# A change to a kernel

A Trainium2 kernel in raw Bass. Each change is traced through the code before it is run; then its result is given, and at the end why.

## The inputs

From the reference program:

~~~python
D_MODEL = 1024
BATCH = 1
SEQ = 512
DEPTH = 2
DEC_BATCH = 8
DEC_SEQ = 8
PAST_LEN = 1024
PAGE_SIZE = 128
CONV_W = 4
RMS_EPS = 1e-6
L2_EPS = 1e-6
N_BRANCH = 3
D_RNN = D_MODEL // 2
LRU_BLOCKS = 8
LRU_BS = D_RNN // LRU_BLOCKS
LRU_C = 8.0
NSA_HEADS = 8
NSA_HD = 64
NSA_KV = 2
NSA_REP = NSA_HEADS // NSA_KV
NSA_WIDTH = NSA_HEADS * NSA_HD
CMP_BLOCK = 32
SLC_BLOCK = 64
N_SEL = 16
WINDOW = 512
Q_BLOCK = 128
ROT_DIM = NSA_HD // 4
ROPE_THETA = 500000.0
DN_HEADS = 4
DN_HD = 128
DN_WIDTH = DN_HEADS * DN_HD
DN_CHUNK = 64
SPLIT_SIZES = (D_RNN, D_RNN, NSA_WIDTH, 2 * N_BRANCH * NSA_KV * NSA_HD, NSA_WIDTH, N_BRANCH * NSA_HEADS,
               3 * DN_WIDTH, DN_WIDTH, DN_HEADS, DN_HEADS, N_BRANCH * D_MODEL)
IN_COLS = (2 * D_RNN + 2 * NSA_WIDTH + 2 * N_BRANCH * NSA_KV * NSA_HD + N_BRANCH * NSA_HEADS
           + 4 * DN_WIDTH + 2 * DN_HEADS + N_BRANCH * D_MODEL)
kernel_name = 'hybrid_rglru_nsa_gdn_step'
~~~

The reference program's inputs, by name, type and shape:

~~~text
x_prompt: float32 [1, 512, 1024]
x_sample: float32 [8, 8, 1024]
cache_nsa_kv: float32 [2, 80, 128, 4, 2, 64]
page_table: int32 [8, 8]
state_nsa_win: float32 [2, 8, 512, 2, 2, 64]
state_lru_h: float32 [2, 8, 512]
state_lru_conv: float32 [2, 8, 3, 512]
state_dn_S: float32 [2, 8, 4, 128, 128]
state_dn_conv: float32 [2, 8, 3, 1536]
norm_gain: float32 [2, 1024]
w_in: float32 [2, 1024, 7968]
lru_conv_w: float32 [2, 4, 512]
lru_conv_b: float32 [2, 512]
lru_wa: float32 [2, 8, 64, 64]
lru_ba: float32 [2, 512]
lru_wx: float32 [2, 8, 64, 64]
lru_bx: float32 [2, 512]
lru_lambda: float32 [2, 512]
nsa_q_norm: float32 [2, 64]
nsa_k_norm: float32 [2, 3, 64]
dn_conv_w: float32 [2, 4, 1536]
dn_A_log: float32 [2, 4]
dn_dt_bias: float32 [2, 4]
dn_o_norm: float32 [2, 128]
w_lru_out: float32 [2, 512, 1024]
w_nsa_out: float32 [2, 512, 1024]
w_dn_out: float32 [2, 512, 1024]
w_out: float32 [2, 1024, 1024]
~~~

## The kernel

This version passes the check below. Parts that the changes do not touch are left out, as marked.

~~~python
from contextlib import ExitStack
import numpy as np
import concourse.bass as bass
from concourse import mybir
F32 = mybir.dt.float32
I32 = mybir.dt.int32
ALU = mybir.AluOpType
ACT = mybir.ActivationFunctionType
AX = mybir.AxisListType
P = 128
D_MODEL, SEQ, DEPTH, DEC_BATCH, DEC_SEQ = 1024, 512, 2, 8, 8
PAST_LEN, PAGE, N_PHYS = 1024, 128, 80
CONV_W, D_RNN, LRU_BLOCKS, LRU_BS = 4, 512, 8, 64
HEADS, HD, KV, REP = 8, 64, 2, 4
CMP, SLC, WINDOW = 32, 64, 512
DN_H, DN_D, DN_W, CHUNK = 4, 128, 512, 128
NBR = 3
ROT, THETA = 16, 500000.0
RMS_EPS = L2_EPS = 1e-6
NEG = -1e30
T_S = DEC_BATCH * DEC_SEQ
T = SEQ + T_S
HALF = T // 2
KT_M = D_MODEL // P
TILES = [(t, min(P, T - t)) for t in range(0, T, P)]
NTILE = len(TILES)
PAGES = PAST_LEN // PAGE
NPB = PAST_LEN // CMP
NCB = SEQ // CMP
NSEL = PAST_LEN // SLC
HIST = CONV_W - 1
S_EXT = HIST + DEC_SEQ
EXT = HIST + SEQ + DEC_BATCH * S_EXT
SIZES = (D_RNN, D_RNN, HEADS * HD, 6 * KV * HD, HEADS * HD, NBR * HEADS, 3 * DN_W, DN_W, DN_H, DN_H, NBR * D_MODEL)
(C_LX, C_LZ, C_Q, C_KV, C_NZ, C_NG, C_DQKV, C_DZ, C_DA, C_DB, C_MG) = (sum(SIZES[:i]) for i in range(len(SIZES)))
NG = NBR * HEADS
NSM = NG + 2 * DN_H
GW = 256
GT = GW // P
def layout(parts):
    at, n = {}, 0
    for name, size in parts:
        at[name] = (n, size)
        n += size
    return at, n
PAR, NPAR = layout([("gain", 8), ("lconv", 16), ("lcb", 4), ("ba", 4), ("bx", 4), ("lam", 4), ("dconv", 48),
                    ("qn", 1), ("kn", 3), ("on", 1)])
CON, NCON = layout([
# ... lines 49 to 54 left out
def constants():
# ... lines 56 to 64 left out
    pos = np.concatenate([np.arange(SEQ), np.tile(PAST_LEN + np.arange(DEC_SEQ), DEC_BATCH)]).astype(np.float32)
# ... lines 66 to 99 left out
EXTN = 3
X0, DC0, QK0, V0, TMP0 = 0, 4608, 11520, 15552, 17344
NARENA = 28224
GRP = 2
A_HEAD = {"x": (X0, 8 * T), "sq": (TMP0, 8 * T), "rstd": (TMP0 + 8 * T, T), "wsm": (26668, 8 * NSM), "prow": (26924, P),
          "lrow": (13824, D_RNN), "drow": (14336, 3 * DN_W), "dhist": (16128, 12 * DEC_BATCH * HIST),
          "dext": (X0, EXTN * EXT), "rowl": (27052, D_RNN), "rowh": (27052 + D_RNN, D_RNN)}
A_LRU = {"ext": (TMP0, 4 * EXT), "u": (19756, 4 * T), "a": (22060, 4 * T), "b": (24364, 4 * T), "t": (QK0, 4 * T),
         "h": (13824, 4 * T)}
A_TMP, NTMP = layout([("XY", GRP * 2 * DN_W), ("B", GRP * DN_W), ("W", GRP * DN_W), ("E", GRP * DN_W), ("bR", GRP * DN_W)])
A_TMP = {n: (TMP0 + at, size) for n, (at, size) in A_TMP.items()}
A_DN = {"c": (DC0, 12 * T), "sq": (TMP0, 8 * T), "kbv": (23488, GRP * 2 * DN_W), "kq": (25536, GRP * 2 * DN_W), "Sa": (27584, DN_W),
        "Sb": (X0 + 32 * P, DN_W), "S0": (X0, 32 * P), "rowd": (23488, 3 * DN_W)}
assert A_TMP["bR"][0] >= TMP0 + 8 * T and TMP0 + NTMP <= A_DN["kbv"][0]
A_NSA = {"qk": (QK0, 7 * T), "v": (V0, 3 * T + 64), "rs": (TMP0, 7 * T), "ktok": (DC0, NTILE * 6 * P), "qb": (TMP0, DEC_BATCH * 64),
         "s": (17856, 1088 + 576), "kt": (19520, PAST_LEN), "kw": (20544, WINDOW), "m": (21376, 8 * T)}
PAGE_AT = [[X0 + 4 * P * k for k in range(PAGES)], [25984 + 4 * P * k for k in range(4)] + [QK0 + 4 * P * k for k in range(4)]]
WIN_AT = [10048, DC0]
A_Z, NZ = layout([("vcb", KV * HD), ("ckv", 2 * 2 * P), ("cpT", P), ("orow", P), ("cp", NPB), ("kcT", NPB),
# ... lines 119 to 121 left out
DN_GROUPS = [(0, 1), (2, 3), (4,)]
N_UNIT = 4 * 2 * HEADS
PRING = 8
def unit(u):
    return u // 16, u // 8 % 2, u // 4 % 2, u % 4
TURNS = [(grp, kb) for grp in range(N_UNIT // 4) for kb in range(grp // 4 + 1)]
TURN_AT = {4 * grp + 5 + kb: j for j, (grp, kb) in enumerate(TURNS)}
VALUE_AT = {at + 2: j for at, j in TURN_AT.items()}
N_SLOT = max(VALUE_AT) + 1
def turns_through(grp):
    return sum(1 for g, _ in TURNS if g < grp)
def out_slot(qt):
    return max(at for at, j in VALUE_AT.items() if TURNS[j][0] // 4 == qt) + 1
def turned(j):
    return ("a_ca", "a_cd")[j % 2], j // 2 + 1
UNITS = ([("sm", 0, h, "V") for h in range(2)]
# ... lines 138 to 142 left out
FIRST = {}
for _i, _u in enumerate(UNITS):
    FIRST.setdefault(_u[:2], _i)
N_ALL = len(UNITS)
U_LX, U_LZ, U_DC, U_Q, U_KV, U_NZ, U_DZ = (FIRST[(k, 0)] for k in ("lx", "lz", "dc", "q", "kv", "nz", "dz"))
U_MG0, U_MG2, U_MG1, U_WO = FIRST[("mg", 0)], FIRST[("mg", 16)], FIRST[("mg", 8)], FIRST[("wo", 0)]
RING, OWR = 2, 2
SLOTS = ([(kind, c) for kind, n in (("lx", 4), ("lz", 4), ("dc", 12), ("q", 4), ("kv", 6), ("nz", 4), ("dz", 4)) for c in range(0, n, GT)]
         + [("mg", 8 * br + j) for br in (0, 2, 1) for j in range(0, 8, GT)] + [("wo", c) for c in range(0, 8, GT)])
SLOT_OF = {(kind, c + t): (g, t) for g, (kind, c) in enumerate(SLOTS) for t in range(GT)}
OW_OF = {8 * br + j: (4 * i + j // GT, j % GT) for i, br in enumerate((0, 2, 1)) for j in range(8)}
PARTS = [4 if kind in ("q", "nz") else 1 for kind, _ in SLOTS]
def last_use(kind, c):
    return FIRST[(kind, c + GT - 1)] + (3 if kind in ("mg", "ow") else 2)
def taken(n, who):
    return sum(1 for _, _, _, w in UNITS[:n] if w == who)
def landed(g):
    return 16 * sum(n for j, n in enumerate(PARTS[:g + 1]) if j % RING == g % RING)
def ow_landed(o):
    return 16 * sum(2 if m >= 8 else 1 for m in range(o + 1) if m % OWR == o % OWR)
def first_col(kind, c):
    return {"lx": C_LX, "lz": C_LZ, "dc": C_DQKV, "dz": C_DZ, "kv": C_KV, "mg": C_MG}[kind] + c * P
def spread(total, n, i):
    return total * (i + 1) // n - total * i // n
SQ = {"dn": 8, "o": 16, "qk": 20}
MS = {"dn": 1, "o": 9, "qk": 13}
LN = {"dn": 0, "o": 8, "qk": 12}
RS = {"dn": 2, "o": 3, "qk": 4}
def chained(eng, done):
    n = [0]
    def link(ins):
        n[0] += 1
        ins.then_inc(done, 1)
        eng.wait_ge(done, n[0])
    return link
KV_OUT = 16 * (1 + 2 * (NTILE - 1) + 1 + DEC_BATCH)
LO_OUT = 16 * 6
LAYER_SEMS = """
par_in lrow_in w_in0 w_in1 ow_in0 ow_in1 par_t sq_ok ms_ok rstd_ok h_ok pj pa pv lam_ok lh_t u_ok lgp
lg at_ok lt_ok lq_ok lru_ok lc_ok lc_in lo_t lo_ok gt_t gt_ok gs_ok nq_y nq_sw nq_r qk_ok kt_t kt_e vc_mm
c_ok c_s c_m c_e c_t c_c c_pv c_n a_s a_m a_p a_r a_n a_t a_ca a_cd a_v z_o
gq_t qb_ok ch_in0 ch_in1 s_pl s_pe s_kt s_ke s_t1 s_t2 s_t3 s_e1 s_e2 s_e3 s_sc s_pv s_cm s_ce
s_cn s_im s_wc s_m s_mw s_wm s_sm s_p s_pw s_tr s_tb s_ta s_mix s_or s_ot s_z dr_in dh_t
conv_ok silu_ok dc_ok sp_abs sp_exp gb_ok n_ok s0_in p_z p_y p_g p_e p_x p_s p_d p_k p_b i_w
i_wm i_x i_xm f_mm f_u f_v f_w m_mm u_mm f_m q_w q_s q_n q_oe b_gl b_pe b_so b_vt
b_vn b_vm b_sn dn_ok mg_ok v_chain a_chain done small_in ln_ok xs_in
""".split()
def hybrid_trunk(nc, dram, out):
    ctx = ExitStack()
    with ctx:
        def sb(name, shape, dt=F32):
            return ctx.enter_context(nc.sbuf_tensor(name, shape, dt))
        con = sb("con", [P, NCON])
        hT = sb("hT", [P, KT_M, T])
        zs = sb("zs", [P, 12, T])
# ... lines 198 to 208 left out
        h0 = sb("h0", [P, 4, DEC_BATCH])
        sm8 = sb("sm8", [P, 12, 8])
        spb = sb("spb", [P, 6, 20])
        g4 = sb("g4", [P, NTILE, DN_H])
        lamn = sb("lamn", [P, 2, 4])
        kcp = sb("kcp", [P, KV, NCB])
        pgt = sb("pgt", [1, DEC_BATCH * PAGES], I32)
        PS = ctx.enter_context(nc.psum_tensor("PS", [P, 8, 512], F32))
        s = {n: ctx.enter_context(nc.semaphore(n)) for n in LAYER_SEMS
                               + ["con_in", "pg_in", "x_in", "x_t", "x_e", "zero", "go", "y_out", "kv_out", "lo_out", "b_out", "xs_out"]}
        xs = nc.dram_tensor("xs", [P, KT_M * T], F32, kind="Internal").ap()
        def C(name, n=None, rows=P, k=0):
            at, size = CON[name]
            n = size if n is None else n
            return con[0:rows, at + k * n:at + (k + 1) * n]
        def prm(name, k=0):
            at = PAR[name][0] + k
            return par[:, at:at + 1]
        def area(where, name, off=0):
            at, size = where[name]
            return arena[:, off + at:off + at + size]
        def zarea(name):
            at, size = A_Z[name]
            return arena[:, Z0 + at:Z0 + at + size]
# ... lines 233 to 252 left out
        KT = area(A_NSA, "kt")
        KW = area(A_NSA, "kw")
# ... lines 255 to 257 left out
        def page(b2, k):
            return arena[:, PAGE_AT[b2][k]:PAGE_AT[b2][k] + 4 * P]
# ... lines 260 to 272 left out
        def xy(li, n, k):
            at = XY0 + li * 2 * DN_W + k * DN_H * n
            return arena[0:n, at:at + DN_H * n].rearrange("p (h n) -> p h n", h=DN_H)
        def xy_new(li, n, sz):
            at, size = XY0 + li * 2 * DN_W, DN_H * n
            return arena[0:n, at:at + 2 * (size + sz)].rearrange("p (x c) -> p x c", x=2)[:, :, 0:size]\
                .rearrange("p x (a c) -> p x a c", c=2 * sz)[:, :, :, 0:sz]
        def blocks(ap, sz, second):
            return ap.rearrange("p (a c) -> p a c", c=2 * sz)[:, :, second * sz:(second + 1) * sz]
# ... lines 282 to 293 left out
        def w_and_q(h, b):
            a, q = wT0 + h * T_S + b * DEC_SEQ, dc0 + h * T + SEQ + b * DEC_SEQ
            return arena[:, a:a + 2 * (q - a)].rearrange("p (x c) -> p x c", x=2)[:, :, 0:DEC_SEQ]
# ... lines 297 to 299 left out
        def halves(ap):
            return ap.rearrange("p (a t) -> p a t", a=2)
        def pair(b):
            return PS[:, b:b + 2, 0:HALF]
        def bank4(b, n=P, rows=P):
            return PS[0:rows, b, 0:4 * P].rearrange("p (h n) -> p h n", h=4)[:, :, 0:n]
        def two_banks(b, rows=P):
            return PS[0:rows, b:b + 2, :].rearrange("p b (h n) -> p (b h) n", h=2)
        def bc(ap, n):
            return ap.unsqueeze(2).to_broadcast([ap.shape[0], ap.shape[1], n])
        def rep(ap, n):
            return ap.unsqueeze(1).to_broadcast([ap.shape[0], n, ap.shape[1]])
        def at_layer(name, l):
            return dram[name][bass.ds(l, 1)]
# ... lines 314 to 316 left out
        def hh(ap, h):
            return ap[:, h * HALF:(h + 1) * HALF]
        block = ctx.enter_context(nc.Block())
        @block.sync
        def _(sp):
            sp.dma_start(con[:], dram["con"]).then_inc(s["con_in"], 16)
            for k, (t, n) in enumerate(TILES):
                src = dram["x_prompt"][0, t:t + n, :] if t < SEQ else dram["x_sample"].rearrange("b t c -> (b t) c")
                sp.dma_start(stage[0:n, k * D_MODEL:(k + 1) * D_MODEL], src).then_inc(s["x_in"], 16)
            sp.dma_start(pgt[:], dram["page_table"].rearrange("b n -> (b n)").unsqueeze(0)).then_inc(s["pg_in"], 16)
            sp.wait_ge(s["pg_in"], 16)
            sp.wait_ge(s["zero"], 2)
            sp.wait_ge(s["x_e"], 10)
            with sp.Fori(0, DEPTH) as l:
                def rows(name, k, src):
                    at, n = PAR[name]
                    sp.dma_start(prow[at + k:at + k + src.shape[0], 0:src.shape[1]], src).then_inc(s["par_in"], 16)
                def vec(name, n):
                    return at_layer(name, l).rearrange("a (j p) -> (a j) p", p=n)
                def mat(name):
                    return at_layer(name, l).rearrange("a w (c p) -> (a w c) p", p=P)
# ... lines 338 to 352 left out
                for k, name in enumerate(("dn_A_log", "dn_dt_bias")):
                    sp.dma_start(dnp[:, k * DN_H:(k + 1) * DN_H], at_layer(name, l).to_broadcast([P, DN_H]))\
                        .then_inc(s["small_in"], 16)
                for k, name in enumerate(("lru_wa", "lru_wx")):
                    for odd in range(2):
                        src = at_layer(name, l).rearrange("a (c o) i d -> (a o) i c d", o=2)[odd]
                        sp.dma_start(wab[odd * HD:(odd + 1) * HD, k, :, odd * HD:(odd + 1) * HD], src)\
                            .then_inc(s["small_in"], 16)
                sp.dma_start(lrow[0:24, :], at_layer("state_lru_conv", l).rearrange("a b k c -> (a b k) c"))\
                    .then_inc(s["lrow_in"], 16)
# ... lines 363 to 366 left out
                w_out = at_layer("w_out", l).rearrange("a (j p) c -> p (a j) c", p=P)
                sp.dma_start(wsm[:, :, 0:NG], w_in[:, :, C_NG:C_NG + NG]).then_inc(s["small_in"], 16)
                sp.dma_start(wsm[:, :, NG:NSM], w_in[:, :, C_DA:C_DA + 2 * DN_H]).then_inc(s["small_in"], 16)
                pages = dram["cache_nsa_kv"].rearrange("l n p k g d -> (l n) p (k g d)")
                wins = at_layer("state_nsa_win", l).rearrange("a b (k p) w g d -> (a b) p k (w g d)", p=P)
                def weights(g):
                    kind, c = SLOTS[g]
                    slot = ring[:, g % RING]
                    if g >= RING:
                        sp.wait_ge(s["pj"], last_use(*SLOTS[g - RING]))
                    if kind in ("q", "nz"):
                        base = C_Q if kind == "q" else C_NZ
                        for t in range(GT):
                            for kvh in range(KV):
                                col = base + kvh * REP * HD + (c + t) * HD
                                sp.dma_start(slot[:, :, t * P + kvh * HD:t * P + (kvh + 1) * HD],
                                             w_in[:, :, col:col + HD]).then_inc(ring_in[g % RING], 16)
                    elif kind == "wo":
                        sp.dma_start(slot, w_out[:, :, c * P:c * P + GW]).then_inc(ring_in[g % RING], 16)
                    else:
                        col = first_col(kind, c)
                        sp.dma_start(slot, w_in[:, :, col:col + GW]).then_inc(ring_in[g % RING], 16)
                def out_weights(o):
                    br, jj = (0, 2, 1)[o // 4], o % 4
                    dst = owr[:, o % OWR]
                    if o >= OWR:
                        sp.wait_ge(s["pj"], last_use("ow", 8 * (0, 2, 1)[(o - OWR) // 4] + GT * ((o - OWR) % 4)))
                    name = ("w_lru_out", "w_nsa_out", "w_dn_out")[br]
                    if br == 1:
                        for kvh in range(KV):
                            src = at_layer(name, l).rearrange("a (g r d) n -> (a g) d r n", g=KV, r=REP)[kvh]
                            sp.dma_start(dst[kvh * HD:(kvh + 1) * HD], src[:, :, jj * GW:(jj + 1) * GW])\
                                .then_inc(ow_in[o % OWR], 16)
                    else:
                        src = at_layer(name, l).rearrange("a (k p) n -> p (a k) n", p=P)
                        sp.dma_start(dst, src[:, :, jj * GW:(jj + 1) * GW]).then_inc(ow_in[o % OWR], 16)
                def cached(b, k0, k1):
                    for k in range(k0, k1):
                        at_page = sp.value_load(pgt[0:1, b * PAGES + k:b * PAGES + k + 1], min_val=0, max_val=N_PHYS - 1)
                        src = pages[bass.ds(sp.snap(at_page + l * N_PHYS), 1)]
                        sp.dma_start(page(b % 2, k), src.rearrange("a p c -> (a p) c")).then_inc((s["ch_in0"], s["ch_in1"])[b % 2], 16)
                def window(b):
                    sp.dma_start(win[b % 2], wins[b]).then_inc((s["ch_in0"], s["ch_in1"])[b % 2], 16)
                weights(0)
                weights(1)
                sp.wait_ge(s["h_ok"], KT_M)
                sp.dma_start(xs, xT.rearrange("p c t -> p (c t)")).then_inc(s["xs_out"], 16)
                for g in range(2, 12):
                    weights(g)
                sp.wait_ge(s["dc_ok"], 1)
                sp.wait_ge(s["conv_ok"], 12)
                for b in range(DEC_BATCH):
                    sp.dma_start(S0[:, b], at_layer("state_dn_S", l).rearrange("a b h d e -> (a b) d h e")[b])\
                        .then_inc(s["s0_in"], 16)
                for g in range(12, 19):
                    weights(g)
                out_weights(0)
                out_weights(1)
                weights(19)
                weights(20)
                sp.wait_ge(s["b_out"], l * 32 + 32)
                sp.wait_ge(s["dn_ok"], 1)
                cached(0, 0, PAGES)
                window(0)
                cached(1, 0, 4)
                for g in (21, 22):
                    weights(g)
                    out_weights(g - 19)
                weights(23)
                weights(24)
                sp.wait_ge(s["kv_out"], l * KV_OUT + KV_OUT)
                sp.wait_ge(s["z_o"], 4)
                sp.wait_ge(s["qb_ok"], 3)
                cached(1, 4, PAGES)
                window(1)
                for b in range(2, DEC_BATCH):
                    sp.wait_ge(s["s_pv"], b - 1)
                    cached(b, 0, PAGES)
                    window(b)
                sp.wait_ge(s["s_pv"], DEC_BATCH)
                sp.wait_ge(s["xs_out"], l * 16 + 16)
                sp.dma_start(xT.rearrange("p c t -> p (c t)"), xs).then_inc(s["xs_in"], 16)
                out_weights(4)
                out_weights(5)
                for g in range(25, 31):
                    weights(g)
                    out_weights(g - 19)
                for g in range(31, len(SLOTS)):
                    weights(g)
                sp.wait_ge(s["done"], 4)
                for name in LAYER_SEMS:
                    sp.sem_clear(s[name])
                sp.sem_inc(s["go"], 1)
        @block.gpsimd
        def _(pool):
            pool.memset(wab[:], 0.0).then_inc(s["zero"], 1)
            pool.memset(gtok[:], 0.0).then_inc(s["zero"], 1)
            with pool.Fori(0, DEPTH) as l:
                def out_l(name):
                    return out[name][bass.ds(l, 1)]
                pool.dma_start(out_l("win_sample")[:, :, 0:WINDOW - DEC_SEQ].rearrange("a b w k g d -> (a b) (w k g d)"),
                               at_layer("state_nsa_win", l)[:, :, DEC_SEQ:].rearrange("a b w k g d -> (a b) (w k g d)"))\
                    .then_inc(s["kv_out"], 16)
                pool.wait_ge(s["lo_ok"], 2)
                for name, r0, n in (("lru_conv_prompt", 0, 3), ("lru_conv_sample", 3, 24)):
                    pool.dma_start(out_l(name).rearrange("a b k c -> (a b k) c"),
                                   rowl[r0:r0 + n].rearrange("p c n -> p (c n)")).then_inc(s["lo_out"], 16)
                for name, r0, n in (("lru_h_prompt", 0, 1), ("lru_h_sample", 1, 8)):
                    pool.dma_start(out_l(name).rearrange("a b c -> (a b) c"),
                                   rowh[r0:r0 + n].rearrange("p c n -> p (c n)")).then_inc(s["lo_out"], 16)
                pool.wait_ge(s["lo_ok"], 3)
                for name, r0, n in (("dn_conv_prompt", 0, 3), ("dn_conv_sample", 3, 24)):
                    pool.dma_start(out_l(name).rearrange("a b k c -> (a b k) c"), rowd[r0:r0 + n]).then_inc(s["lo_out"], 16)
                pool.wait_ge(s["gs_ok"], 2)
                pool.wait_ge(s["dc_ok"], 1)
                def beta_rows(k):
                    n = TILES[k][1]
                    R = C("R" if k < 4 else "Rs", P)[0:n, 0:n]
                    for h in range(DN_H):
                        at = NG + DN_H + h
                        ins = nc.gpsimd.tensor_scalar(tmp["bR"][0:n, k % GRP, h, 0:n], R, gtok[0:n, k, at:at + 1], None, ALU.mult)
                    ins.then_inc(s["p_z"], 1)
                def unit_xy(k):
                    n = TILES[k][1]
                    at = XY0 + k % GRP * 2 * DN_W
                    nc.gpsimd.tensor_copy(arena[0:n, at:at + 2 * DN_H * n].rearrange("p (h n) -> p h n", n=n),
                                          rep(ident[0:n, 0:n], 2 * DN_H)).then_inc(s["p_y"], 1)
# ... lines 494 to 498 left out
                for k in (2, 3, 4):
# ... lines 500 to 504 left out
                    unit_xy(k)
                pool.dma_start(out_l("dn_S_prompt").rearrange("a b h d e -> d (a b h) e"), states[4]).then_inc(s["b_out"], 16)
                pool.wait_ge(s["p_e"], NTILE)
                pool.wait_ge(s["b_pe"], 1)
                for h in range(DN_H):
                    nc.gpsimd.tensor_tensor(S0[:, :, h], S0[:, :, h], bc(tmp["E"][:, 0, h, DEC_SEQ - 1:T_S:DEC_SEQ], P), ALU.mult)\
                        .then_inc(s["b_gl"], 1)
                pool.wait_ge(s["b_sn"], DN_H)
                pool.dma_start(out_l("dn_S_sample").rearrange("a b h d e -> d (a b h) e"),
                               S0.rearrange("p b h e -> p (b h) e")).then_inc(s["b_out"], 16)
                for k, (t, n) in enumerate(TILES):
                    pool.wait_ge(s["kt_e"], k + 1)
                    if t < SEQ:
                        dst = out_l("kv_prompt").rearrange("a b t k g d -> (a b t) (k g d)")
                        pool.dma_start(dst[t:t + n], ktok[0:n, k, 0:4 * P]).then_inc(s["kv_out"], 16)
                        dst = out_l("win_prompt").rearrange("a b t k g d -> (a b t) (k g d)")
                        pool.dma_start(dst[t:t + n], ktok[0:n, k, 4 * P:6 * P]).then_inc(s["kv_out"], 16)
                    else:
                        dst = out_l("kv_sample").rearrange("a b t k g d -> (a b t) (k g d)")
                        pool.dma_start(dst, ktok[0:n, k, 0:4 * P]).then_inc(s["kv_out"], 16)
                        dst = out_l("win_sample").rearrange("a b w k g d -> (a b) w (k g d)")
                        for b in range(DEC_BATCH):
                            pool.dma_start(dst[b, WINDOW - DEC_SEQ:], ktok[b * DEC_SEQ:(b + 1) * DEC_SEQ, k, 4 * P:6 * P])\
                                .then_inc(s["kv_out"], 16)
                pool.wait_ge(s["kv_out"], l * KV_OUT + KV_OUT)
                pool.wait_ge(s["lo_out"], l * LO_OUT + LO_OUT)
                pool.wait_ge(s["b_out"], l * 32 + 32)
                pool.sem_inc(s["done"], 1)
                pool.wait_ge(s["go"], l + 1)
            for k, (t, n) in enumerate(TILES):
                dst = out["y_prompt"][0, t:t + n, :] if t < SEQ else out["y_sample"].rearrange("b t c -> (b t) c")
                pool.wait_ge(s["x_e"], 10 + 2 * k + 2)
                pool.dma_start(dst, stage[0:n, k * D_MODEL:(k + 1) * D_MODEL]).then_inc(s["y_out"], 16)
            pool.wait_ge(s["y_out"], 16 * NTILE)
        @block.tensor
        def _(pe):
            mm = nc.tensor.matmul
            def turn(dst, src):
                return nc.tensor.transpose(dst, src, ident[0:src.shape[0], 0:src.shape[0]])
            pe.wait_ge(s["con_in"], 16)
            pe.wait_ge(s["x_in"], 16 * NTILE)
            for k, (t, n) in enumerate(TILES):
                for h in range(2):
                    u = 2 * k + h
                    if u >= 4:
                        pe.wait_ge(s["x_e"], u - 3)
                    for c in range(4):
                        j = 4 * h + c
                        ins = turn(PS[:, u % 4, c * P:c * P + n], stage[0:n, k * D_MODEL + j * P:k * D_MODEL + (j + 1) * P])
                    ins.then_inc(s["x_t"], 1)
            pe.wait_ge(s["x_e"], 10)
            with pe.Fori(0, DEPTH) as l:
                emitted = [0]
                def evicted(u):
                    who = UNITS[u][3]
                    pe.wait_ge(s["pa"] if who == "A" else s["pv"], taken(u + 1, who))
                def dense():
                    for u, (kind, c, h, _) in enumerate(UNITS):
# ... lines 563 to 565 left out
                        if kind == "sm":
                            pe.wait_ge(s["small_in"], 8 * 16)
                            steps = [(wsm[:, j, :], hh(hT[:, j], h)) for j in range(KT_M)]
                            dst = PS[0:NSM, u % 2, 0:HALF]
                        elif kind == "ow":
# ... lines 571 to 574 left out
                            if c % 8 == 0 and h == 0:
# ... lines 576 to 578 left out
                                else:
                                    pe.wait_ge(s[("lru_ok", "", "dn_ok")[br]], 1)
                            steps = [(owr[:, o % OWR, k, t * P:(t + 1) * P], hh(zs[:, 4 * br + k], h)) for k in range(4)]
                        else:
# ... lines 583 to 585 left out
                            if kind == "wo" and c == 0 and h == 0:
                                pe.wait_ge(s["mg_ok"], 32)
                            src = mT if kind == "wo" else hT
                            steps = [(ring[:, g % RING, j, t * P:(t + 1) * P], hh(src[:, j], h)) for j in range(KT_M)]
# ... lines 590 to 596 left out
                def fill(n, end):
                    for _ in range(n):
                        if emitted[0] < end:
                            next(stream)
                def dense_to(end):
                    while emitted[0] < end:
                        next(stream)
                steps_of = {}
                def step(name):
                    steps_of[name] = steps_of.get(name, 0) + 1
                    began[(name, steps_of[name])] = emitted[0]
# ... lines 608 to 660 left out
                for n in range(8):
                    fill(4, U_MG0)
                    pe.wait_ge(s["sq_ok"], SQ["dn"] + n + 1)
                    if n >= 2:
                        pe.wait_ge(s["ln_ok"], LN["dn"] + n - 1)
                    for h in range(2):
                        ins = mm(PS[:, 4 + 2 * (n % 2) + h, 0:HALF], C("ones"), dsq[:, n, h * HALF:(h + 1) * HALF],
# ... lines 668 to 674 left out
                for group in DN_GROUPS:
                    for li, k in enumerate(group):
                        t, n = TILES[k]
                        sfx = "" if t < SEQ else "s"
                        U, R, I = (C(x, P)[0:n, 0:n] for x in ("U" + sfx, "R" + sfx, "ident"))
# ... lines 680 to 722 left out
                    for lev in range(levels):
                        sz = 1 << lev
                        for li, k in enumerate(group):
                            n = TILES[k][1]
                            X = xy(li, n, 0)
# ... lines 728 to 852 left out
                for n in range(7):
# ... lines 854 to 863 left out
                    fill(3, U_MG2)
                pe.wait_ge(s["ln_ok"], LN["qk"] + 7)
                for n in range(7):
                    fill(4, U_MG2)
# ... lines 868 to 1035 left out
                pe.sem_inc(s["done"], 1)
                pe.wait_ge(s["go"], l + 1)
            for k, (t, n) in enumerate(TILES):
                for h in range(2):
                    u = 2 * k + h
                    if u >= 4:
                        pe.wait_ge(s["x_e"], 10 + u - 3)
                    for c in range(4):
                        ins = turn(PS[0:n, u % 4, c * P:(c + 1) * P], xT[:, 4 * h + c, t:t + n])
                    ins.then_inc(s["x_t"], 1)
        @block.scalar
        def _(act):
            A = nc.scalar.activation
            act.wait_ge(s["x_e"], 10)
            with act.Fori(0, DEPTH) as l:
                link = chained(act, s["a_chain"])
                gone = [0]
                def take_to(end):
                    for u in range(gone[0], end):
                        kind, c, h, who = UNITS[u]
                        if who != "A":
                            continue
                        act.wait_ge(s["pj"], u + 1)
                        ps = PS[:, u % 2, 0:HALF]
                        if kind == "lz":
                            ins = A(hh(zs[:, c], h), ps, ACT.Silu)
                        elif kind == "dc":
                            if h == 0 and c == 0:
                                act.wait_ge(s["xs_out"], l * 16 + 16)
                            if h == 0 and c >= EXTN:
                                act.wait_ge(s["conv_ok"], c - EXTN + 1)
                            e = dext[:, c % EXTN]
                            if h == 0:
                                ins = A(e[:, HIST:HIST + HALF], ps, ACT.Copy)
                            else:
                                A(e[:, HIST + HALF:HIST + SEQ], ps[:, 0:SEQ - HALF], ACT.Copy)
                                ins = A(e[:, HIST + SEQ:EXT].rearrange("p (b t) -> p b t", t=S_EXT)[:, :, HIST:],
                                        ps[:, SEQ - HALF:HALF].rearrange("p (b t) -> p b t", t=DEC_SEQ), ACT.Copy)
                        elif kind == "kv":
                            if c == 0 and h == 0:
                                act.wait_ge(s["lc_ok"], 1)
                                act.wait_ge(s["conv_ok"], 12)
                            ins = A(hh(qk7[:, 4 + c // 2] if c % 2 == 0 else vT[:, c // 2], h), ps, ACT.Copy)
                        elif kind in ("nz", "dz"):
                            if kind == "dz" and c == 0 and h == 0:
                                act.wait_ge(s["gt_ok"], 2)
                            ins = A(hh(zs[:, {"nz": 4, "dz": 8}[kind] + c], h), ps, ACT.Copy)
                        else:
                            i = (u - U_MG0) // 2
                            if i >= 2:
                                act.wait_ge(s["pv"], taken(u - 2, "V"))
                            ins = A(sg[:, i % 2], ps, ACT.Tanh, scale=0.5)
                        ins.then_inc(s["pa"], 1)
                    gone[0] = max(gone[0], end)
                def take_before(name, count):
                    take_to(began[(name, count)])
# ... lines 1092 to 1132 left out
                A(dnp[:, 0:DN_H], dnp[:, 0:DN_H], ACT.Exp).then_inc(s["sp_exp"], 1)
                for n in range(8):
                    take_before("ms_ok", MS["dn"] + n + 1)
                    act.wait_ge(s["ms_ok"], MS["dn"] + n + 1)
                    A(halves(dsq[:, n]), pair(4 + 2 * (n % 2)), ACT.Ln, bias=C("eps")).then_inc(s["ln_ok"], 1)
                act.wait_ge(s["ln_ok"], LN["dn"] + 8)
                A(dsq[:], dsq[:], ACT.Exp, scale=-0.5).then_inc(s["rstd_ok"], 1)
                take_before("p_g", 1)
                act.wait_ge(s["n_ok"], 8)
                act.wait_ge(s["lo_out"], l * LO_OUT + LO_OUT)
                for group in DN_GROUPS:
                    for li, k in enumerate(group):
                        t, n = TILES[k]
                        eG, eR, ekb = sm8[0:n, 9, 0:4], sm8[0:n, 9, 4:8], sm8[0:n, 11, 0:4]
                        beta = gtok[0:n, k, NG + DN_H:NSM]
                        take_before("p_g", 4 * k + 1)
                        act.wait_ge(s["p_g"], 4 * k + 1)
                        if li == 0 and k:
                            take_before("m_mm", k - 1)
# ... lines 1152 to 1192 left out
                for n in range(DN_H):
                    take_before("ms_ok", MS["o"] + n + 1)
                    act.wait_ge(s["ms_ok"], MS["o"] + n + 1)
                    A(halves(dc[:, 4 + n]), pair(4 + 2 * (n % 2)), ACT.Ln, bias=C("eps"), scale=1.0 / DN_D)\
                        .then_inc(s["ln_ok"], 1)
                act.wait_ge(s["ln_ok"], LN["o"] + DN_H)
                A(dc[:, 4:8], dc[:, 4:8], ACT.Exp, scale=-0.5).then_inc(s["rstd_ok"], 1)
                take_to(U_MG0)
# ... lines 1201 to 1203 left out
                act.wait_ge(s["pv"], taken(U_KV, "V"))
                act.wait_ge(s["dn_ok"], 1)
                for n in range(7):
                    A(rs7[:, n], qk7[:, n], ACT.Square).then_inc(s["sq_ok"], 1)
                for n in range(7):
                    take_before("ms_ok", MS["qk"] + n + 1)
                    act.wait_ge(s["ms_ok"], MS["qk"] + n + 1)
                    A(halves(rs7[:, n]), pair(4 + 2 * (n % 2)), ACT.Ln, bias=C("eps"), scale=1.0 / HD)\
                        .then_inc(s["ln_ok"], 1)
                act.wait_ge(s["ln_ok"], LN["qk"] + 7)
                A(rs7[:], rs7[:], ACT.Exp, scale=-0.5).then_inc(s["rstd_ok"], 1)
                take_before("nq_sw", 7)
# ... lines 1216 to 1278 left out
                act.sem_inc(s["done"], 1)
                act.wait_ge(s["go"], l + 1)
        @block.vector
        def _(dve):
            V = nc.vector
            stt = V.scalar_tensor_tensor
            def mul(dst, a, b):
                return V.tensor_tensor(dst, a, b, ALU.mult)
            def add(dst, a, b):
                return V.tensor_tensor(dst, a, b, ALU.add)
            def sub(dst, a, b):
                return V.tensor_tensor(dst, a, b, ALU.subtract)
            dve.wait_ge(s["con_in"], 16)
            for k, (t, n) in enumerate(TILES):
                for h in range(2):
                    u = 2 * k + h
                    dve.wait_ge(s["x_t"], u + 1)
                    V.tensor_copy(xT[:, 4 * h:4 * h + 4, t:t + n], bank4(u % 4, n)).then_inc(s["x_e"], 1)
            dve.wait_ge(s["x_e"], 10)
            with dve.Fori(0, DEPTH) as l:
                link = chained(dve, s["v_chain"])
                def softplus_tail(n):
                    x, y, d, z, q = (spb[:, i, 0:n] for i in (5, 1, 2, 3, 4))
                    link(V.tensor_scalar(d, y, 2.0, None, ALU.add))
                    link(V.reciprocal(d, d))
                    link(mul(z, y, d))
                    link(mul(d, z, z))
                    link(V.tensor_scalar(q, d, 1.0 / 17, None, ALU.mult))
                    for k in (15, 13, 11, 9, 7, 5, 3):
                        link(stt(out=q, in0=q, scalar=1.0 / k, in1=d, op0=ALU.add, op1=ALU.mult))
                    link(stt(out=q, in0=q, scalar=1.0, in1=z, op0=ALU.add, op1=ALU.mult))
                    link(V.tensor_scalar(x, x, 0.0, None, ALU.max))
                    link(stt(out=q, in0=q, scalar=2.0, in1=x, op0=ALU.mult, op1=ALU.add))
                def conv(dst, ext, w, bias, done):
                    es = ext[:, HIST + SEQ:EXT].rearrange("p (b t) -> p b t", t=S_EXT)
                    ds = dst[:, SEQ:T].rearrange("p (b t) -> p b t", t=DEC_SEQ)
                    for j in range(CONV_W):
                        for k, (d, e) in enumerate(((dst[:, 0:SEQ], ext[:, j:j + SEQ]), (ds, es[:, :, j:j + DEC_SEQ]))):
# ... lines 1317 to 1322 left out
                            if j == CONV_W - 1 and k == 1:
                                ins.then_inc(done, 1)
                            else:
                                link(ins)
                gone = [0]
                def take_to(end):
                    for u in range(gone[0], end):
                        kind, c, h, who = UNITS[u]
                        if who != "V":
                            continue
                        dve.wait_ge(s["pj"], u + 1)
                        ps = PS[:, u % 2, 0:HALF]
                        if kind == "sm":
                            ins = V.tensor_copy(hh(gT[0:NSM], h), ps[0:NSM])
                        elif kind == "lx":
                            e = lext[:, c]
                            if h == 0:
                                ins = V.tensor_copy(e[:, HIST:HIST + HALF], ps)
                            else:
                                V.tensor_copy(e[:, HIST + HALF:HIST + SEQ], ps[:, 0:SEQ - HALF])
                                ins = V.tensor_copy(e[:, HIST + SEQ:EXT].rearrange("p (b t) -> p b t", t=S_EXT)[:, :, HIST:],
                                                    ps[:, SEQ - HALF:HALF].rearrange("p (b t) -> p b t", t=DEC_SEQ))
                        elif kind == "q":
                            ins = V.tensor_copy(hh(qk7[:, c], h), ps)
                        elif kind == "ow":
                            br, j, i = c // 8, c % 8, (u - U_MG0) // 2
                            dve.wait_ge(s["pa"], taken(u, "A"))
                            dst = hh(mT[:, j], h)
                            if br == 0:
                                ins = stt(out=dst, in0=sg[:, i % 2], scalar=1.0, in1=ps, op0=ALU.add, op1=ALU.mult)
                            else:
                                if i >= 18:
                                    dve.wait_ge(s["mg_ok"], i - 17)
                                stt(out=mpr[:, i % 2], in0=sg[:, i % 2], scalar=1.0, in1=ps, op0=ALU.add, op1=ALU.mult)                                    .then_inc(s["pv"], 1)
                                dve.wait_ge(s["pv"], taken(u + 1, "V"))
                                add(dst, dst, mpr[:, i % 2]).then_inc(s["mg_ok"], 1)
                                continue
                        else:
                            if c == 0 and h == 0:
                                dve.wait_ge(s["xs_in"], 16)
                            x = hh(xT[:, c], h)
                            ins = stt(out=x, in0=ps, scalar=0.5, in1=x, op0=ALU.mult, op1=ALU.add)
                        ins.then_inc(s["pv"], 1)
                    gone[0] = max(gone[0], end)
                def take_before(name, count):
                    take_to(began[(name, count)])
# ... lines 1369 to 1383 left out
                dve.wait_ge(s["lh_t"], 1)
                rows = PS[:, 4, 0:P].rearrange("p (c n) -> p c n", c=4)
                for c in range(4):
                    V.tensor_copy(lext[:, c, HIST + SEQ:EXT].rearrange("p (b t) -> p b t", t=S_EXT)[:, :, 0:HIST],
                                  rows[:, c, 0:24].rearrange("p (b t) -> p b t", t=HIST))
                V.tensor_copy(h0[:], rows[:, :, 24:32])
                dve.wait_ge(s["dh_t"], 1)
                link(V.tensor_copy(dhist, PS[:, 3, 0:12 * 24]))
                dve.sem_inc(s["lc_in"], 1)
                dve.wait_ge(s["xs_out"], l * 16 + 16)
                V.memset(dext[:, :, 0:HIST], 0.0)
                take_to(U_LX + 2)
                dve.wait_ge(s["gt_t"], 1)
                V.tensor_copy(gtok[:, 0:4, :], PS[:, 2, 0:4 * NSM].rearrange("p (k n) -> p k n", k=4)).then_inc(s["gt_ok"], 1)
                V.tensor_copy(gtok[0:T_S, 4, :], PS[0:T_S, 2, 4 * NSM:5 * NSM]).then_inc(s["gt_ok"], 1)
                take_to(U_LZ)
                dve.wait_ge(s["pv"], taken(U_LZ, "V"))
                for c in range(4):
                    conv(lu[:, c], lext[:, c], lambda j: prm("lconv", 4 * j + c), prm("lcb", c), s["u_ok"])
                def tails(dst, ext):
                    V.tensor_copy(dst[:, 0:HIST], ext[:, SEQ:SEQ + HIST])
                    return V.tensor_copy(dst[:, HIST:27].rearrange("p (b t) -> p b t", t=HIST),
                                         ext[:, HIST + SEQ:EXT].rearrange("p (b t) -> p b t", t=S_EXT)[:, :, DEC_SEQ:])
                for c in range(4):
                    tails(cst[:, c], lext[:, c])
                def mix(c):
                    e = dext[:, c % EXTN]
                    link(V.tensor_copy(e[:, HIST + SEQ:EXT].rearrange("p (b t) -> p b t", t=S_EXT)[:, :, 0:HIST],
                                       dhist[:, c * 24:(c + 1) * 24].rearrange("p (b t) -> p b t", t=HIST)))
                    u = U_DC + 2 * c + 1
                    dve.wait_ge(s["pa"], taken(u + 1, "A"))
                    ins = tails(cst[:, 4 + c], e)
                    if c == 11:
                        ins.then_inc(s["dc_ok"], 1)
                    conv(dc[:, c], e, lambda j: prm("dconv", 12 * j + c), None, s["conv_ok"])
# ... lines 1419 to 1445 left out
                x = spb[:, 5, :].rearrange("p (k h) -> p k h", h=DN_H)
                dve.wait_ge(s["small_in"], 8 * 16)
                link(add(x, gtok[:, :, NG:NG + DN_H], rep(dnp[:, DN_H:2 * DN_H], NTILE)))
                stt(out=spb[:, 0, :], in0=spb[:, 5, :], scalar=-1.0, in1=spb[:, 5, :], op0=ALU.mult, op1=ALU.max).then_inc(s["sp_abs"], 1)
# ... lines 1450 to 1463 left out
                for group in DN_GROUPS:
                    for li, k in enumerate(group):
# ... lines 1466 to 1469 left out
                        D = tmp["W"][0:n, li, :, 0:n]
# ... lines 1471 to 1484 left out
                        B, Q = tmp["B"][0:n, li, :, 0:n], kq[0:n, li, :, P:P + n]
# ... lines 1486 to 1545 left out
                dve.wait_ge(s["b_pe"], 2)
                V.tensor_copy(vn, bank4(2, P, T_S)).then_inc(s["b_vn"], 1)
                take_before("b_pe", 3)
                dve.wait_ge(s["b_pe"], 3)
# ... lines 1550 to 1553 left out
                add(q_s, q_s, within).then_inc(s["b_so"], 1)
                dve.wait_ge(s["b_vn"], 1)
                for h in range(DN_H + 1):
                    if h < DN_H:
# ... lines 1558 to 1560 left out
                        mul(bvm[h % 2][0:T_S].rearrange("p (b e) -> p b e", b=DEC_BATCH),
                            rep(vn[:, h, :], DEC_BATCH), bc(C("bmask")[0:T_S], P)).then_inc(s["b_vm"], 1)
                    if h >= 1:
                        g = h - 1
# ... lines 1565 to 1567 left out
                        add(S0[:, :, g], S0[:, :, g],
                            PS[:, 4 + 2 * (g % 2):6 + 2 * (g % 2), :].rearrange("p a (b e) -> p (a b) e", e=P))\
                            .then_inc(s["b_sn"], 1)
                take_to(U_MG0)
                dve.wait_ge(s["rstd_ok"], RS["o"])
                for n in range(DN_H):
                    link(stt(out=dc[:, n], in0=dc[:, n], scalar=prm("on"), in1=dc[:, 4 + n], op0=ALU.mult, op1=ALU.mult))
                dve.wait_ge(s["silu_ok"], 4)
                mul(zs[:, 8:12], zs[:, 8:12], dc[:, 0:4]).then_inc(s["dn_ok"], 1)
                dve.wait_ge(s["dn_ok"], 1)
                take_before("ms_ok", MS["qk"] + 7)
                dve.wait_ge(s["rstd_ok"], RS["qk"])
# ... lines 1580 to 1601 left out
                def gate(qt, br):
                    return gtok[:, qt, br * HEADS:(br + 1) * HEADS].rearrange("p (g r) -> p r g", g=KV)
# ... lines 1604 to 1735 left out
                dve.sem_inc(s["done"], 1)
# ... lines 1737 to 1743 left out
_INS = ["x_prompt", "x_sample", "cache_nsa_kv", "page_table", "state_nsa_win", "state_lru_h", "state_lru_conv",
# ... lines 1745 to 1747 left out
_OUTS = [
# ... lines 1749 to 1756 left out
def kernel(**inputs):
# ... lines 1758 to 1763 left out
    for key, a in arrays.items():
        dram[key[3:]] = nc.dram_tensor(key, a.shape, mybir.dt.from_np(a.dtype), kind="ExternalInput").ap()
    for name, shape in _OUTS:
        out[name] = nc.dram_tensor("out_" + name, shape, F32, kind="ExternalOutput").ap()
# ... lines 1768 to 1771 left out
~~~

## The check

Each version is built for the chip and then run in the instruction-level simulator with its race detector on. The run must end, and the outputs must be finite and agree with the reference within bounds. A version can fail by a data race, a semaphore race, a deadlock, NaN or inf, wrong values, a read of memory that it has not written, or a refusal by the build. The simulator fills memory that was never written with NaN and refuses most reads of bytes that still belong to an earlier tile.

## Change 1, to the kernel above

~~~diff
--- before.py
+++ after.py
@@ -185,7 +185,7 @@
 s_cn s_im s_wc s_m s_mw s_wm s_sm s_p s_pw s_tr s_tb s_ta s_mix s_or s_ot s_z dr_in dh_t
 conv_ok silu_ok dc_ok sp_abs sp_exp gb_ok n_ok s0_in p_z p_y p_g p_e p_x p_s p_d p_k p_b i_w
 i_wm i_x i_xm f_mm f_u f_v f_w m_mm u_mm f_m q_w q_s q_n q_oe b_gl b_pe b_so b_vt
-b_vn b_vm b_sn dn_ok mg_ok v_chain a_chain done small_in ln_ok xs_in
+b_vn b_vm b_sn dn_ok mg_ok v_chain a_chain done small_in ln_ok xs_in kv_out lo_out b_out xs_out
 """.split()
 def hybrid_trunk(nc, dram, out):
     ctx = ExitStack()
@@ -215,7 +215,7 @@
         pgt = sb("pgt", [1, DEC_BATCH * PAGES], I32)
         PS = ctx.enter_context(nc.psum_tensor("PS", [P, 8, 512], F32))
         s = {n: ctx.enter_context(nc.semaphore(n)) for n in LAYER_SEMS
-                               + ["con_in", "pg_in", "x_in", "x_t", "x_e", "zero", "go", "y_out", "kv_out", "lo_out", "b_out", "xs_out"]}
+                               + ["con_in", "pg_in", "x_in", "x_t", "x_e", "zero", "go", "y_out"]}
         xs = nc.dram_tensor("xs", [P, KT_M * T], F32, kind="Internal").ap()
         def C(name, n=None, rows=P, k=0):
             at, size = CON[name]
@@ -424,7 +424,7 @@
                 out_weights(1)
                 weights(19)
                 weights(20)
-                sp.wait_ge(s["b_out"], l * 32 + 32)
+                sp.wait_ge(s["b_out"], 32)
                 sp.wait_ge(s["dn_ok"], 1)
                 cached(0, 0, PAGES)
                 window(0)
@@ -434,7 +434,7 @@
                     out_weights(g - 19)
                 weights(23)
                 weights(24)
-                sp.wait_ge(s["kv_out"], l * KV_OUT + KV_OUT)
+                sp.wait_ge(s["kv_out"], KV_OUT)
                 sp.wait_ge(s["z_o"], 4)
                 sp.wait_ge(s["qb_ok"], 3)
                 cached(1, 4, PAGES)
@@ -444,7 +444,7 @@
                     cached(b, 0, PAGES)
                     window(b)
                 sp.wait_ge(s["s_pv"], DEC_BATCH)
-                sp.wait_ge(s["xs_out"], l * 16 + 16)
+                sp.wait_ge(s["xs_out"], 16)
                 sp.dma_start(xT.rearrange("p c t -> p (c t)"), xs).then_inc(s["xs_in"], 16)
                 out_weights(4)
                 out_weights(5)
@@ -526,9 +526,9 @@
                         for b in range(DEC_BATCH):
                             pool.dma_start(dst[b, WINDOW - DEC_SEQ:], ktok[b * DEC_SEQ:(b + 1) * DEC_SEQ, k, 4 * P:6 * P])\
                                 .then_inc(s["kv_out"], 16)
-                pool.wait_ge(s["kv_out"], l * KV_OUT + KV_OUT)
-                pool.wait_ge(s["lo_out"], l * LO_OUT + LO_OUT)
-                pool.wait_ge(s["b_out"], l * 32 + 32)
+                pool.wait_ge(s["kv_out"], KV_OUT)
+                pool.wait_ge(s["lo_out"], LO_OUT)
+                pool.wait_ge(s["b_out"], 32)
                 pool.sem_inc(s["done"], 1)
                 pool.wait_ge(s["go"], l + 1)
             for k, (t, n) in enumerate(TILES):
@@ -1061,7 +1061,7 @@
                             ins = A(hh(zs[:, c], h), ps, ACT.Silu)
                         elif kind == "dc":
                             if h == 0 and c == 0:
-                                act.wait_ge(s["xs_out"], l * 16 + 16)
+                                act.wait_ge(s["xs_out"], 16)
                             if h == 0 and c >= EXTN:
                                 act.wait_ge(s["conv_ok"], c - EXTN + 1)
                             e = dext[:, c % EXTN]
@@ -1139,7 +1139,7 @@
                 A(dsq[:], dsq[:], ACT.Exp, scale=-0.5).then_inc(s["rstd_ok"], 1)
                 take_before("p_g", 1)
                 act.wait_ge(s["n_ok"], 8)
-                act.wait_ge(s["lo_out"], l * LO_OUT + LO_OUT)
+                act.wait_ge(s["lo_out"], LO_OUT)
                 for group in DN_GROUPS:
                     for li, k in enumerate(group):
                         t, n = TILES[k]
@@ -1390,7 +1390,7 @@
                 dve.wait_ge(s["dh_t"], 1)
                 link(V.tensor_copy(dhist, PS[:, 3, 0:12 * 24]))
                 dve.sem_inc(s["lc_in"], 1)
-                dve.wait_ge(s["xs_out"], l * 16 + 16)
+                dve.wait_ge(s["xs_out"], 16)
                 V.memset(dext[:, :, 0:HIST], 0.0)
                 take_to(U_LX + 2)
                 dve.wait_ge(s["gt_t"], 1)
~~~

### Trace

1. The diff, in order.
 - `LAYER_SEMS` gains `kv_out lo_out b_out xs_out`.
 - The extra list that builds `s` loses the same four names.
 - sp: `b_out` threshold `l * 32 + 32` becomes 32, `kv_out` becomes `KV_OUT`, and `xs_out` becomes 16.
 - pool: the three waits before `done` become `KV_OUT`, `LO_OUT` and 32.
 - act: the `xs_out` wait at the first "dc" unit becomes 16, and the `lo_out` wait before the DN groups becomes `LO_OUT`.
 - dve: the `xs_out` wait before the `dext` memset becomes 16.
 - No buffer, PSUM bank, shape, operand or index changes.

2. Names. `s = {n: ... for n in LAYER_SEMS + ["con_in", "pg_in", "x_in", "x_t", "x_e", "zero", "go", "y_out"]}`. The four names move from one operand of the sum to the other, so each is still allocated once and the total number of semaphores is unchanged. `.split()` takes the appended words on the same line as separate names. Every `s["kv_out"]` and the like still resolves.

3. What the move alters at run time. At the layer end sp runs `sp.wait_ge(s["done"], 4)`, then `for name in LAYER_SEMS: sp.sem_clear(s[name])`, then `sp.sem_inc(s["go"], 1)`. The four counters now return to 0 after layer 0, so a threshold for layer 1 has to be the one-layer amount.

4. Amounts for one layer, counted from the increments.
 - `kv_out`: the win_sample copy at the layer top gives 16. Tiles k = 0..3 give two DMAs each, 8 × 16 = 128. Tile k = 4 gives kv_sample 16 plus 8 × 16 = 128. The sum is 16 + 128 + 16 + 128 = 288. `KV_OUT = 16 * (1 + 2 * 4 + 1 + 8)` = 288.
 - `lo_out`: three loops of two DMAs, 6 × 16 = 96 = `LO_OUT`.
 - `b_out`: dn_S_prompt 16 and dn_S_sample 16 give 32.
 - `xs_out`: one DMA on sp gives 16.
 Each new threshold is the full amount for its counter, so no wait can be met by a subset of the DMAs. The DMA page of the Trainium skill says that only the full increment shows that the data has landed, and every threshold here is that full total.

5. Values over the two trips. Layer 0: `l * X + X` was X, so the conditions are the same as before. Layer 1 in the old code started at X and waited for 2X. In the new code it starts at 0 and waits for X. For `kv_out` that is 0 to 288 against the old 288 to 576. For `xs_out` it is 0 to 16 against 16 to 32. The awaited DMAs are the same ones.

6. Can an increment from layer 0 arrive after the clear and leave a residue? For `kv_out`, `lo_out` and `b_out`, pool waits for 288, 96 and 32 before `pool.sem_inc(s["done"], 1)`, and these are all the increments of the layer. For `xs_out`, sp itself runs `sp.wait_ge(s["xs_out"], 16)` before the reload of `xT`, long before the clear on the same queue. No increment remains in flight when sp clears.

7. Can an increment from layer 1 arrive before the clear and be lost? The earliest one is pool's win_sample copy at the top of the loop, which has no data wait of its own. The statement that ends the previous trip is `pool.wait_ge(s["go"], l + 1)`, and sp raises `go` only after the whole clear loop. `go` is not in `LAYER_SEMS`, so it counts 1, 2. The `xs_out` DMA is issued by sp after its own clears. Both are therefore ordered after the clear.

8. Can the clear overtake a wait that is still pending, which would hang that engine or be flagged?
 - sp's waits on `b_out`, `kv_out` and `xs_out` precede the clear in sp's own stream.
 - pool's three waits stand directly before its `done` increment.
 - act's waits on `xs_out` (in `take_to`, first dc unit) and `lo_out` precede `act.sem_inc(s["done"], 1)`.
 - dve's wait on `xs_out` precedes `dve.sem_inc(s["done"], 1)`.
 - The fourth `done` increment is PE's, and PE shows no wait on these names.
 A wait holds its own sequencer, so each engine's `done` increment follows its waits. With `done` at 4 all of them have passed.

9. Could layer 1 pass a wait early on a stale value? act at `xs_out >= 16` in layer 1 would pass at once if the counter still held 16. act reaches layer 1 only after `act.wait_ge(s["go"], l + 1)`, after the clear. The same `go` wait should stand for dve among lines 1737 to 1743, which are left out. dve relied on that gate already for `pj` and the other layer counters, all of which restart at 0 with constant thresholds.

10. Circular waits. sp waits for `b_out` 32 before `cached(0, ...)`. The two increments come from pool, as before, and only the numeric base has changed. sp's wait on `kv_out` 288 needs pool's tile stores, again unchanged. No new edge appears inside a layer, and `done` → clear → `go` existed already.

11. After the loop. Layer 1's clear sets the four counters to 0. The printed code after the loop waits on `x_e` and `y_out` only, so nothing there expects an accumulated total of 576 or 32. The output DMAs of layer 1 had landed before pool's `done`.

12. Unseen lines. A further wait of the form `l * ...` on one of these names in a left-out stretch of sp, pe, act or dve would ask for twice the amount in layer 1 and stall. All printed waits on the four names, nine in number, are converted. The verdict rests on those.

13. Weighing. The riskiest new access is the `sem_clear` of counters fed by DMAs. It is closed for three by pool's full-count waits before `done`, and for `xs_out` by sp's own wait. Pool's increments of the next layer are closed off by `pool.wait_ge(s["go"], l + 1)`. The forecast is that the kernel behaves as before and passes, with the remaining doubt confined to a wait on these names in an unseen line.

Verdict before the run: it passes the check (chance of passing: 95 in 100).

### Result

The version deadlocked.

~~~text
DeadlockException: Deadlock detected!
simulate(): machine quiescent with 52 timeline(s) still parked — deadlock:
  core 0 I-1835: parked on Pool's wait for descriptor-ring space: semaphore 238 is at 16 and must reach 304, the software DGE's count for a DMA issued earlier. If it was cleared without a dma_reset, or decremented other than by inc_swdge_sem(mode="sub"), Pool hangs here on hardware too.
  core 0 I-385: parked on SemWait { wait: SyncWait { sync_type: semaphore, id: 240, ant_name: Some("b_out"), wait_mode: sem_ge_imm, wait_value: Some(32), wait_reg: None }, receive_overhead_ns: 0 }
  core 0 I-3874: parked on SemWait { wait: SyncWait { sync_type: semaphore, id: 103, ant_name: Some("w_in1"), wait_mode: sem_ge_imm, wait_value: Some(272), wait_reg: None }, receive_overhead_ns: 29 }
[cut]
~~~

## Why change 1 failed

Another version passed the same check. Against the failing version (the hunks that bear on the fault; 3 others are left out):

~~~diff
--- before.py
+++ after.py
@@ -185,7 +185,7 @@
 s_cn s_im s_wc s_m s_mw s_wm s_sm s_p s_pw s_tr s_tb s_ta s_mix s_or s_ot s_z dr_in dh_t
 conv_ok silu_ok dc_ok sp_abs sp_exp gb_ok n_ok s0_in p_z p_y p_g p_e p_x p_s p_d p_k p_b i_w
 i_wm i_x i_xm f_mm f_u f_v f_w m_mm u_mm f_m q_w q_s q_n q_oe b_gl b_pe b_so b_vt
-b_vn b_vm b_sn dn_ok mg_ok v_chain a_chain done small_in ln_ok xs_in kv_out lo_out b_out xs_out
+b_vn b_vm b_sn dn_ok mg_ok v_chain a_chain done small_in ln_ok xs_in xs_out st_ok kvo_ok
 """.split()
 def hybrid_trunk(nc, dram, out):
     ctx = ExitStack()
@@ -215,7 +215,7 @@
         pgt = sb("pgt", [1, DEC_BATCH * PAGES], I32)
         PS = ctx.enter_context(nc.psum_tensor("PS", [P, 8, 512], F32))
         s = {n: ctx.enter_context(nc.semaphore(n)) for n in LAYER_SEMS
-                               + ["con_in", "pg_in", "x_in", "x_t", "x_e", "zero", "go", "y_out"]}
+                               + ["con_in", "pg_in", "x_in", "x_t", "x_e", "zero", "go", "y_out", "kv_out", "lo_out", "b_out"]}
         xs = nc.dram_tensor("xs", [P, KT_M * T], F32, kind="Internal").ap()
         def C(name, n=None, rows=P, k=0):
             at, size = CON[name]
@@ -526,9 +528,10 @@
                         for b in range(DEC_BATCH):
                             pool.dma_start(dst[b, WINDOW - DEC_SEQ:], ktok[b * DEC_SEQ:(b + 1) * DEC_SEQ, k, 4 * P:6 * P])\
                                 .then_inc(s["kv_out"], 16)
-                pool.wait_ge(s["kv_out"], KV_OUT)
-                pool.wait_ge(s["lo_out"], LO_OUT)
-                pool.wait_ge(s["b_out"], 32)
+                pool.wait_ge(s["kv_out"], l * KV_OUT + KV_OUT)
+                pool.sem_inc(s["kvo_ok"], 1)
+                pool.wait_ge(s["lo_out"], l * LO_OUT + LO_OUT)
+                pool.wait_ge(s["b_out"], l * 32 + 32)
                 pool.sem_inc(s["done"], 1)
                 pool.wait_ge(s["go"], l + 1)
             for k, (t, n) in enumerate(TILES):
@@ -1139,7 +1142,7 @@
                 A(dsq[:], dsq[:], ACT.Exp, scale=-0.5).then_inc(s["rstd_ok"], 1)
                 take_before("p_g", 1)
                 act.wait_ge(s["n_ok"], 8)
-                act.wait_ge(s["lo_out"], LO_OUT)
+                act.wait_ge(s["lo_out"], l * LO_OUT + LO_OUT)
                 for group in DN_GROUPS:
                     for li, k in enumerate(group):
                         t, n = TILES[k]
~~~

Pool issues every DMA that increments `kv_out`, so those DMAs are SWDGE. The message supplies the deciding rule: Pool's wait for descriptor-ring space uses the software DGE's own count of the semaphore, and clearing the semaphore without a `dma_reset` does not reset that count.

Layer 0 adds `KV_OUT` = 288 to `kv_out`. With the name now in `LAYER_SEMS`, `sp.sem_clear(s[name])` zeroes it. The win_sample copy at the top of layer 1 raises it to 16, while the software count stands at 288 + 16 = 304. A later Pool instruction that needs ring space waits for 304 and parks. The message gives only id 238, but it prints `b_out` as id 240, and `kv_out` stands two names before `b_out` in the changed `LAYER_SEMS`; 16 and 304 also fit no other counter. The waits on `b_out` 32 and `w_in1` 272 are likely consequences.

The repair returns `kv_out`, `lo_out` and `b_out` to the uncleared list and restores `l * KV_OUT + KV_OUT` and `l * LO_OUT + LO_OUT`; this is a cure. `xs_out` stays cleared and passes, being issued from sp through HWDGE. By the message, a chip hangs too: "Pool hangs here on hardware too".

The trace in hindsight. Step 3 is where the gap opened, though its sentence holds for the written waits: "The four counters now return to 0 after layer 0, so a threshold for layer 1 has to be the one-layer amount." It assumed that the semaphore's value is the only record of its count. Steps 5 to 7 and 9 then tested the printed waits and the clear's order, and these are correct, as are 288, 96, 32 and the nine waits. Step 10's "No new edge appears inside a layer" is false: Pool's ring-space wait, which no printed line writes, now needs 304 from a counter restarted at 0. Step 11 has the same gap: it looks only at the waits printed after the loop, while Pool still issues the `y_out` DMAs there, after layer 1's clear. Step 13 inherits this in calling the clear closed and in confining the remaining doubt to a wait in an unseen line.

Steps 4, 7 and 10 name pool or sp as the source of some of the DMAs, but no step asked whether Pool's software DGE keeps a count of its own. In the printed passing code every `pool.dma_start` increments `kv_out`, `lo_out`, `b_out` or `y_out`, all kept out of `LAYER_SEMS`, while the printed DMAs on cleared semaphores come from sp. That split, with `xs_out` the one moved name fed by sp, marked the other three as suspect.

To carry over. When a change starts clearing a semaphore that DMAs increment, check which engine issues them: for Pool's software DGE, a clear without a `dma_reset` leaves its count ahead of the semaphore, even when every DMA has landed and every explicit wait is ordered.
